# A change to a kernel

A Trainium2 kernel in Tile. Each change is traced through the code before it is run; then its result is given, and at the end why.

## The inputs

From the reference program:

~~~python
D_MODEL = 2048
BATCH = 1
SEQ = 256
DEPTH = 2
N_A_LAYERS = DEPTH // 2
N_B_LAYERS = DEPTH - N_A_LAYERS
SSD_EXPAND = 2
SSD_D_INNER = SSD_EXPAND * D_MODEL
SSD_HEAD_DIM = 64
SSD_N_HEADS = SSD_D_INNER // SSD_HEAD_DIM
SSD_N_GROUPS = 8
SSD_HEADS_PER_GROUP = SSD_N_HEADS // SSD_N_GROUPS
SSD_D_STATE = 128
SSD_CONV_W = 4
SSD_CHUNK = 256
SSD_BC_DIM = SSD_N_GROUPS * SSD_D_STATE
SSD_CONV_DIM = SSD_D_INNER + 2 * SSD_BC_DIM
SSD_IN_DIM = SSD_D_INNER + SSD_CONV_DIM + SSD_N_HEADS
DIL_PATTERNS = ((128, 1), (512, 4), (2048, 16))
DIL_N_GROUPS = len(DIL_PATTERNS)
DIL_HEADS = 8
DIL_HEAD_DIM = 128
DIL_Q_WIDTH = DIL_N_GROUPS * DIL_HEADS * DIL_HEAD_DIM
DIL_OUT_WIDTH = DIL_HEADS * DIL_HEAD_DIM
DIL_IN_DIM = DIL_Q_WIDTH + DIL_OUT_WIDTH
DIL_KV_DIM = 2 * DIL_Q_WIDTH
DIL_BLOCK = 128
DEEPNORM_ALPHA = (2 * DEPTH) ** 0.25
DEEPNORM_BETA = (8 * DEPTH) ** -0.25
LN_EPS = 1e-5
RMS_EPS = 1e-5
kernel_name = "hybrid_yoco_ssd_dilated_alibi_deepnorm"
def setup_inputs(seed: int = 0) -> dict:
    key = jax.random.key(seed)
    ks = jax.random.split(key, 20)
    f32 = jnp.float32
    nA, nB, D = N_A_LAYERS, N_B_LAYERS, D_MODEL
    nrm = lambda k, shp, sc: jax.random.normal(k, shp, f32) * sc
    dt0 = jnp.exp(jax.random.uniform(ks[8], (nA, SSD_N_HEADS), f32,
                                     np.log(1e-3), np.log(1e-1)))
    return {
        "x": nrm(ks[0], (BATCH, SEQ, D), 1.0),
        "c": nrm(ks[1], (BATCH, D), 1.0),
        "ada_w": nrm(ks[2], (DEPTH, D, 3 * D), 0.1 * D ** -0.5),
        "ada_b": nrm(ks[3], (DEPTH, 3 * D), 0.01),
        "ln_g": 1.0 + nrm(ks[4], (DEPTH, D), 0.01),
        "ln_b": nrm(ks[5], (DEPTH, D), 0.01),
        "a_in_w": nrm(ks[6], (nA, D, SSD_IN_DIM), D ** -0.5),
        "a_conv_w": nrm(ks[7], (nA, SSD_CONV_W, SSD_CONV_DIM), SSD_CONV_W ** -0.5),
        "a_conv_b": nrm(ks[9], (nA, SSD_CONV_DIM), 0.01),
        "a_dt_bias": dt0 + jnp.log(-jnp.expm1(-dt0)),
        "a_A_log": jnp.log(jax.random.uniform(ks[10], (nA, SSD_N_HEADS), f32, 1.0, 16.0)),
        "a_D": 1.0 + nrm(ks[11], (nA, SSD_N_HEADS), 0.01),
        "a_norm_g": 1.0 + nrm(ks[12], (nA, SSD_D_INNER), 0.01),
        "a_out_w": nrm(ks[13], (nA, SSD_D_INNER, D), DEEPNORM_BETA * SSD_D_INNER ** -0.5),
        "kv_w": nrm(ks[14], (D, DIL_KV_DIM), D ** -0.5),
        "b_in_w": nrm(ks[15], (nB, D, DIL_IN_DIM), D ** -0.5),
        "b_out_w": nrm(ks[16], (nB, DIL_OUT_WIDTH, D), DEEPNORM_BETA * DIL_OUT_WIDTH ** -0.5),
    }
def setup_inputs(seed=0):
    import zlib
    import numpy as np
    out = dict(_drawn_inputs(seed))
    spreads = {}
    factors = {'ada_b': 6.572, 'ln_g': 4.032, 'ln_b': 3.886, 'a_conv_b': 8.0, 'a_D': 8.0, 'a_norm_g': 8.0}
    for name, (base, spread) in spreads.items():
        noise = np.random.default_rng([zlib.crc32(name.encode()), seed]).standard_normal(out[name].shape)
        drawn = base * np.exp(spread * noise) if base else spread * noise
        out[name] = __import__('jax').numpy.asarray(drawn.astype(out[name].dtype))
    for name, factor in factors.items():
        out[name] = (out[name] * factor).astype(out[name].dtype)
    return out
~~~

## The kernel

This version passes the check below. Parts that the changes do not touch are left out, as marked.

~~~python
from contextlib import ExitStack
import numpy as np
import concourse.bass as bass
import concourse.tile as tile
from concourse import mybir
from concourse._compat import with_exitstack
F32 = mybir.dt.float32
F32R = mybir.dt.float32r
I32 = mybir.dt.int32
AF = mybir.ActivationFunctionType
ALU = mybir.AluOpType
AX = mybir.AxisListType
PSUM = bass.MemoryType.PSUM
DRAM = bass.MemoryType.DRAM
P = 128
L = 256
D = 2048
KT = D // P
DI = 4096
G = 8
HPG = 8
NH = 64
H = 8
NG = 3
ALPHA = 4.0 ** 0.25
EPS = 1e-5
SCALE = 128.0 ** -0.5
NEG = -1.0e30
SLOPES = [2.0 ** (-8.0 * n / 24.0) for n in range(1, 25)]
_SIZES = [("adab", 2 * 3 * 16), ("convw", 48 * 4), ("convb", 48), ("normg", 32),
# ... lines 31 to 35 left out
NPAR = _o
CI, CT, CM, NCONST = 0, 128, 256, 384
CD, CG, NBIAS = 0, 384, 384 + 384 + 256
@with_exitstack
def trunk(ctx, tc, xT, x, c, par, cst, bias, lnrow, ada, wdt, win, wxs, wout, wk, wv, wbin, wbout, out):
    nc = tc.nc
    V, S, T, PO = nc.vector, nc.scalar, nc.tensor, nc.gpsimd
    cons = ctx.enter_context(tc.tile_pool(name="cons", bufs=1))
    wp = ctx.enter_context(tc.tile_pool(name="wp", bufs=3))
    act = ctx.enter_context(tc.tile_pool(name="act", bufs=1))
    sm = ctx.enter_context(tc.tile_pool(name="sm", bufs=2))
    dr = ctx.enter_context(tc.tile_pool(name="dr", bufs=2, space=DRAM))
    mm = ctx.enter_context(tc.tile_pool(name="mm", bufs=4, space=PSUM))
    aux = None
    def bcast(dst, src, off=0):
        nc.sync.dma_start(dst, bass.AP(tensor=src.tensor, offset=src.offset + off,
                                       ap=[[0, P], [1, dst.shape[-1]]]))
    cb_ = cons.tile([P, D], F32, name="cb_")
    NB = OFF["adab"][1]
    adab_ = cons.tile([P, NB], F32, name="adab")
    prm = cons.tile([P, NPAR - NB], F32, name="prm")
    crow = prm[:48, :P + KT]
    nc.scalar.dma_start(crow, c)
    cc = cons.tile([P, NCONST], F32, name="cc")
    def pv(name):
        a, b = OFF[name]
        return prm[:, a - NB:b - NB]
# ... lines 63 to 65 left out
    cons.tile([P, 32], F32, name="pad")
    SHORT, LONG = (16, 16), (0, 0)
    PLACES = ((0, 0), (32, 32), (48, 48), (8, 8), (16, 48), (48, 16), (0, 32), (32, 0), (0, 16), (16, 0), (24, 24), (16, 32))
    def rows(t, b):
        return t.rearrange("(j r) n -> r j n", r=2)[b]
    def load_piece(src):
        raw = wp.tile([P, 1024], F32, name="raw", bufs=6)
        nc.sync.dma_start(raw, src)
        return raw
    def halves_at(off):
        return [wp.tile([P, 1088], F32R, name=n, bufs=4)[:, o:o + 1024] for n, o in zip(("whi", "wlo"), off)]
    def split(raw, into=None, after=None, off=(0, 0)):
        hi, lo = into or halves_at(off)
        copied.append(S.activation(hi, raw, AF.Copy))
        with tc.issue_after(after) if after is not None else ExitStack():
            latest.append(V.tensor_tensor(lo, raw, hi.bitcast(F32), op=ALU.subtract))
        return hi.rearrange("p (k n) -> p k n", k=2), lo.rearrange("p (k n) -> p k n", k=2)
    jobs, latest, copied, pin = [], [], [], [None]
    upcoming, ready, owed = [], [], []
    def settle():
        while owed:
            with tc.issue_after(copied[-1].ins), tc.issue_after(latest[-1].ins):
                owed.pop(0)()
    def first_or(src, q, off=(0, 0)):
        return ready.pop() if ready else split(load_piece(src[q]), off=off)
    def begin_next():
        if upcoming:
            src, q, off = upcoming.pop(0)
            ready.append(split(load_piece(src[q]), off=off))
    def behind_next():
        stack = ExitStack()
        if ready:
            stack.enter_context(tc.issue_after(copied[-1].ins))
            stack.enter_context(tc.issue_after(latest[-1].ins))
        return stack
    def background(n, every=1):
        state[0] += n
        while state[0] >= every and jobs:
            state[0] -= every
            jobs.pop(0)()
    state = [0]
    def cm_piece(src, q, ps, ahi, alo, k0=0, k1=KT, w=None, after=None, ks=(0, 1)):
        hi, lo = w or split(load_piece(src[q]), after=after, off=SHORT)
        for k in ks:
            kt = 2 * q + k
            for n in range(4):
                o = ps[n // 2][:, n % 2, :]
                c_ = slice(n * P, n * P + P)
                first = kt == k0 and n % 2 == 0
                T.matmul(o, hi[:, k, c_], ahi[:, kt, :], start=first, stop=False, skip_group_check=True)
                T.matmul(o, hi[:, k, c_], alo[:, kt, :], start=False, stop=False, skip_group_check=True)
                T.matmul(o, lo[:, k, c_], ahi[:, kt, :], start=False, stop=kt == k1 - 1, skip_group_check=True)
    def acc_pair(pool=None):
        return [(pool or mm).tile([P, 2, L], F32, name="acc") for _ in range(2)]
    def cm_quad(src, ahi, alo, rate=(0, 1), k0=0, off=SHORT):
        ps = acc_pair()
        for q in range(k0 // 2, KT // 2):
            w = first_or(src, q, off)
            if q == KT // 2 - 1:
                begin_next()
            cm_piece(src, q, ps, ahi, alo, k0=k0, w=w)
            background(*rate)
        return ps
    def cm_wide(src, dst, rate=(0, 1), moving=None, later=False, off=SHORT):
        both, high = moving or (lambda kt: xp[:, kt], lambda kt: xhi[:, kt, :])
        ps = acc_pair()
        for q in range(KT // 4):
            w = first_or(src, q, off)
            if q == 1:
                settle()
            if q == KT // 4 - 1:
                begin_next()
            hi, lo = (t.rearrange("p k n -> p (k n)").rearrange("p (k n) -> p k n", k=4) for t in w)
            for k in range(4):
                kt = 4 * q + k
                for n in range(2):
                    T.matmul(ps[n], hi[:, k, n * P:n * P + P], both(kt), start=kt == 0, stop=False,
                             skip_group_check=True)
                for n in range(2):
                    T.matmul(ps[n][:, 0, :], lo[:, k, n * P:n * P + P], high(kt), start=False, stop=kt == KT - 1,
                             skip_group_check=True)
            background(*rate)
        def put():
            for n in range(2):
                S.activation(dst[:, n, :], ps[n][:, 1, :], AF.Copy)
                V.tensor_tensor(dst[:, n, :], ps[n][:, 0, :], dst[:, n, :], op=ALU.add)
        if later:
            owed.append(put)
        else:
            with behind_next():
                put()
    def tiles(ps):
        return [ps[n // 2][:, n % 2, :] for n in range(4)]
    def tm_piece(src, q, ps, ahi, alo, k0=0, k1=KT, w=None):
        tm_mults(q, w or split(load_piece(src[q])), ps, ahi, alo, k0, k1, range(2))
    def tm_mults(q, w, ps, ahi, alo, k0, k1, blocks, cols=slice(0, 512)):
        hi, lo = (t[:, :, cols] for t in w)
        for k in range(2):
            kt = 2 * q + k
            for b in blocks:
                h_, l_ = ahi(kt)[:, b * P:b * P + P], alo(kt)[:, b * P:b * P + P]
                o, part = ps[b][:, cols], cols != slice(0, 512)
                T.matmul(o, h_, hi[:, k, :], start=kt == k0, stop=False, skip_group_check=part)
                T.matmul(o, h_, lo[:, k, :], start=False, stop=False, skip_group_check=part)
                end = T.matmul(o, l_, hi[:, k, :], start=False, stop=kt == k1 - 1, skip_group_check=part)
        return end
    def tm_pair():
        return [mm.tile([P, 512], F32, name="acc") for _ in range(2)]
    def tm_chunk(src, ahi, alo, nk=KT, rate=(0, 1), k0=0, pre=None, split_end=0):
        ps = tm_pair()
        n = nk // 2 - split_end
        for q in range(k0 // 2, n):
            if pre:
                pre(q)
            w = first_or(src, q)
            if q == 1:
                settle()
            if q == nk // 2 - 1:
                begin_next()
            tm_piece(src, q, ps, ahi, alo, k0, nk, w=w)
            background(*rate)
        held = [(q, split(load_piece(src[q]))) for q in range(n, nk // 2)]
        for b in range(2):
            for q, w in held:
                tm_mults(q, w, ps, ahi, alo, k0, nk, (b,))
        return ps
    def split_act(dst_hi, dst_lo, val, hi_engine=None):
        S.activation(dst_hi, val, AF.Copy)
        return V.tensor_tensor(dst_lo, val, dst_hi.bitcast(F32), op=ALU.subtract)
    magic = cons.tile([P, 2], I32, name="magic")
    V.memset(magic, 0x5F3759DF)
    def rsqrt(v, tag):
        y = sm.tile(list(v.shape), F32, name=tag + "y")
        sh = sm.tile(list(v.shape), I32, name=tag + "s")
        V.tensor_scalar(sh, v.bitcast(I32), 1, None, op0=ALU.logical_shift_right)
        V.tensor_tensor(y.bitcast(I32), magic[:, :v.shape[1]], sh, op=ALU.subtract)
        t = sm.tile(list(v.shape), F32, name=tag + "t")
        for _ in range(3):
            V.tensor_tensor(t, y, y, op=ALU.mult)
            V.scalar_tensor_tensor(t, t, -0.5, v, op0=ALU.mult, op1=ALU.mult)
            V.scalar_tensor_tensor(y, t, 1.5, y, op0=ALU.add, op1=ALU.mult)
        return y
    def rsqrt1(v, tag):
        y = sm.tile([P, 1], F32, name=tag + "y", bufs=1)
        t = sm.tile([P, 1], F32, name=tag + "t", bufs=1)
        V.tensor_scalar(y.bitcast(I32), v.bitcast(I32), -0.5, float(0x5F3759DF - (1 << 22) - (1 << 31)),
                        op0=ALU.mult, op1=ALU.add)
        for _ in range(3):
            V.scalar_tensor_tensor(t, y, v, y, op0=ALU.mult, op1=ALU.mult)
            V.scalar_tensor_tensor(y, t, -1.5, y, op0=ALU.add, op1=ALU.mult)
        return y
    KIND = ("shift", "scale", "gate")
    mod = [cons.tile([P, KT, 3], F32, name=f"mod{i}") for i in range(2)]
    gated = [dr.tile([D], F32, name=f"gated{i}", bufs=1) for i in range(2)]
    adab = adab_.rearrange("p (i k j) -> p i k j", i=2, j=3)
    def shift(i, kt):
        return mod[i][:, kt, 0:1]
    def scale(i, kt):
        return mod[i][:, kt, 1:2]
    def ada_load(pool, layer, kind, ct):
        raw = pool.tile([P, D], F32, name="araw", bufs=2)
        nc.sync.dma_start(raw, ada[layer, KIND.index(kind), ct])
        return raw
    def ada_dot(layer, kind, ct, raw):
        j = KIND.index(kind)
        with tc.issue_after(pin[0]) if pin[0] is not None else ExitStack():
            return V.scalar_tensor_tensor(raw, raw, 1.0, cb_, op0=ALU.mult, op1=ALU.mult,
                                   accum_out=mod[layer][:, ct, j:j + 1])
    def ada_bias(layer, kts, kinds):
        m = mod[layer][:, kts, kinds]
        return V.tensor_tensor(m, m, adab[:, layer, kts, kinds], op=ALU.add)
    def gate_out(layer):
        ada_bias(layer, slice(0, KT), slice(2, 3))
        pt = aux.tile([P, 512], F32, name="aux")[:KT, :P]
        T.transpose(pt, mod[layer][:, :, 2], ident)
        row = sm.tile([KT, P], F32, name="row", bufs=1)
        V.tensor_copy(row, pt)
        nc.sync.dma_start(gated[layer].rearrange("(k p) -> k p", p=P), row)
    def queue(pool, cols):
        loaded = [ada_load(pool, *cols[0])]
        def step(i):
            raw = loaded.pop(0)
            if i + 1 < len(cols):
                loaded.append(ada_load(pool, *cols[i + 1]))
            ada_dot(*cols[i], raw)
        jobs.extend(lambda i=i: step(i) for i in range(len(cols)))
    def drain():
        while jobs:
            jobs.pop(0)()
    hp = act.tile([P, 2, KT, L], F32R, name="actT")
    hhi, hlo = hp[:, 0], hp[:, 1]
    slots = ctx.enter_context(tc.tile_pool(name="slots", bufs=1))
    with ExitStack() as cA:
        pa = cA.enter_context(tc.tile_pool(name="pa", bufs=1))
        pxs = cA.enter_context(tc.tile_pool(name="pxs", bufs=2))
        y = [slots.tile([P, 2, 512], F32, name=f"s{g}") for g in range(G)]
        def as_cm(t):
            return t.rearrange("p b n -> p (b n)").rearrange("p (i l) -> p i l", i=4)
        dtT = pa.tile([P, 2, NH], F32, name="dtT")
        vv = pa.tile([P, 128], F32, name="vv")
        cumT = pa.tile([P, 2, NH], F32, name="cumT")
        dec = pa.tile([P, 2, NH], F32, name="dec")
        cumd = dr.tile([64, L], F32, name="cumd", bufs=1)
        with ExitStack() as cS:
            wp1 = cS.enter_context(tc.tile_pool(name="wp1", bufs=2))
            p0 = cS.enter_context(tc.tile_pool(name="p0", bufs=2))
            szt = [p0.tile([P, 2, 512], F32, name="sz") for _ in range(2)]
# ... lines 273 to 277 left out
            def conv(ps, ct, dst):
                w = pv("convw")[:, 4 * ct:4 * ct + 4]
                acc = p0.tile([P, L], F32, name="cacc", bufs=3)
                S.activation(acc, ps, AF.Identity, bias=pv("convb")[:, ct:ct + 1], scale=w[:, 3:4])
                for j in (2, 1, 0):
                    o = 3 - j
                    V.scalar_tensor_tensor(acc[:, o:], ps[:, :L - o], w[:, j:j + 1], acc[:, o:],
                                           op0=ALU.mult, op1=ALU.add)
                S.activation(dst, acc, AF.Silu)
            def bc_conv(g, t):
                for i in range(2):
                    bc[g + i] = p0.tile([P, 2, L], F32, name="bcm", bufs=3)
                    conv(t[2 * i], 32 + g + i, bc[g + i][:, 0, :])
                    conv(t[2 * i + 1], 40 + g + i, bc[g + i][:, 1, :])
            def xs_conv(g, t):
                xs[g] = pxs.tile([P, 4, L], F32, name="xs")
                for i in range(4):
                    conv(t[i], 4 * g + i, xs[g][:, i, :])
            def hh_(kt):
                return hhi[:, kt, :]
            def hl_(kt):
                return hlo[:, kt, :]
            def xs_wide(g):
                xs[g] = pxs.tile([P, 4, L], F32, name="xs")
                for w in range(2):
                    t = xs[g][:, 2 * w:2 * w + 2, :]
                    cm_wide(wxs[2 * g - 4 + w], t, rate=R, moving=(lambda kt: hp[:, :, kt, :], hh_),
                            off=PLACES[2 * g - 4 + w])
                    for n in range(2):
                        conv(t[:, n, :], 4 * g + 2 * w + n, t[:, n, :])
            def product(kind, g, pre=None):
                if kind == "xs" and g > 1:
                    return xs_wide(g)
                src, k0, part = begun.get((kind, g), (None, 0, None))
                if src is None:
                    src = win[{"bc": g // 2, "xs": 4 + g, "z": 6 + g}[kind]]
                if kind == "z":
                    ps = tm_chunk(src, hh_, hl_, rate=R, k0=k0, pre=pre)
                    if g not in sz:
                        sz[g] = p0.tile([P, 2, 512], F32, name="sz")
# ... lines 318 to 322 left out
                    return
                ps = cm_quad(src, hhi, hlo, rate=R, k0=k0, off=BC[g] if kind == "bc" else SHORT)
                t = tiles(ps)
                if part is not None:
# ... lines 327 to 335 left out
            with ExitStack() as c0:
                pe = c0.enter_context(tc.tile_pool(name="pe", bufs=2))
                full = pe.tile([P, P], F32, name="ones", bufs=1)
                V.memset(full, 1.0)
                def warm(n, at, after=None):
                    for _ in range(n):
                        with tc.issue_after(after.ins) if after is not None else ExitStack():
                            after = T.matmul(at[:, 0, :P], full, full, start=True, stop=True)
                    return after
                at = mm.tile([P, 2, L], F32, name="acc")
                last = warm(6, at)
                crow2 = pe.tile([48, P + KT], F32R, name="crow", bufs=1)
                V.tensor_copy(crow2, crow)
                V.tensor_tensor(crow2[32:, :P], crow[32:, :P], crow2[32:, :P].bitcast(F32), op=ALU.subtract)
                with tc.tile_pool(name="ec", bufs=4, space=PSUM) as ec:
                    for n in range(4):
                        cps = ec.tile([P, 512], F32, name="cps")
                        for j in range(4):
                            with tc.issue_after(last.ins):
                                last = T.matmul(cps[:, j * P:j * P + P],
                                                crow2[:, P + 4 * n + j:P + 4 * n + j + 1].to_broadcast([48, P]),
                                                crow2[:, :P], start=True, stop=True)
                        S.activation(cb_[:, 512 * n:512 * n + 512], cps, AF.Silu)
                    last = warm(14, at, last)
                ex = c0.enter_context(tc.tile_pool(name="ex", bufs=4, space=PSUM))
# ... lines 361 to 363 left out
                def fetch():
                    i = len(raws)
                    if i < len(cols):
                        raws.append(ada_load((wp1, pe)[i // 2 % 2], *cols[i]))
                def fetch_x(kt):
                    xts[kt // 2] = pe.tile([P, 2, L], F32, name="xt")
                    (nc.sync if kt else nc.scalar).dma_start(xts[kt // 2], xT[:, kt:kt + 2, :])
                def h_step():
                    _, kind, kt = cols[h_step.i]
                    raw = raws[h_step.i]
                    h_step.i += 1
                    if kind == "scale" and kt % 2 == 0 and 0 < kt < KT - 2:
                        fetch_x(kt + 2)
                    if not kt and kind == "scale":
                        part0 = mod[0][:, 0, 2:3]
                        V.scalar_tensor_tensor(raw[:, :D // 2], raw[:, :D // 2], 1.0, cb_[:, :D // 2], op0=ALU.mult,
# ... lines 380 to 392 left out
                    if kind == "shift":
# ... lines 394 to 397 left out
                        t = pe.tile([P, L], F32, name="htmp")
                        with tc.issue_after(highs[-1]) if 0 < kt < 4 else ExitStack():
                            S.activation(t, xts[kt // 2][:, kt % 2, :], AF.Identity, bias=shift(0, kt),
                                         scale=scale(0, kt))
                        h_step.t, h_step.high = t, S.activation(hhi[:, kt, :], t, AF.Copy)
                        highs.append(h_step.high.ins)
                        late.append(lambda: V.tensor_tensor(hlo[:, kt, :], t, hhi[:, kt, :].bitcast(F32),
                                                            op=ALU.subtract))
# ... lines 406 to 410 left out
                for row in ("b4:0. b6:0. h z2:0. z1:0. b2:0 x1:0 h", "b2:1. x1:1. z1:1. z4:0 h h",
# ... lines 412 to 414 left out
                    for w in row.split():
                        if w == two:
                            n = -2 if sum(o[0] == -2 for o in order) == sum(o[0] == -1 for o in order) else -1
                            order.append((n, sum(o[0] == n for o in order), False))
                        else:
                            order.append((w[:2], int(w[3]), w[-1] == "."))
                order[-5:-5] = [("dt", 0, False), ("dt", 1, False)]
                source = {"dt": wdt, -2: win[0], -1: win[4], **{n: p[0] for n, p in zip(names, begun.values())}}
                pss = {-2: first[0], -1: first[1]}
                pieces = []
                def fetch_piece():
                    if len(pieces) < len(order):
                        k, q, _ = order[len(pieces)]
                        pieces.append(load_piece(source[k][q]))
                def begin_piece(i):
                    pieces.append(wp.tile([P, 1024], F32, name="raw", bufs=6))
                    nc.sync.dma_start(pieces[i][:, :512], source[order[i][0]][order[i][1]][:, :512])
                def end_piece(i):
                    nc.sync.dma_start(pieces[i][:, 512:], source[order[i][0]][order[i][1]][:, 512:])
                begin, done, ended, halves = {}, set(), [], {}
                def plain(i, after):
                    k = order[i][0]
                    begin[k] = 0
                    if k not in pss:
                        pss[k] = acc_pair()
                    for n in range(4):
                        with tc.issue_after(after.ins):
                            after = T.matmul(pss[k][n // 2][:, n % 2, :], pieces[i][:, n * P:n * P + P], plain.t,
                                             start=n % 2 == 0, stop=False, skip_group_check=True)
                    return after
                def high_half(i):
                    halves[i] = halves_at(SHORT)
                    copied.append(S.activation(halves[i][0][:, 512:], pieces[i][:, 512:], AF.Copy))
                def low_half(i):
                    hi, lo = (t[:, 512:] for t in halves[i])
                    latest.append(V.tensor_tensor(lo, pieces[i][:, 512:], hi.bitcast(F32), op=ALU.subtract))
                    halves[i] = [t.rearrange("p (k n) -> p k n", k=2) for t in halves[i]]
                nc.scalar.dma_start(adab_, par[:, :NB])
# ... lines 453 to 485 left out
                with tc.issue_after(latest[-1].ins):
                    pin[0] = late.pop()().ins
                with tc.issue_after(h_step.high.ins), tc.issue_after(pin[0]):
                    high_half(2)
                    low_half(2)
                fetch_piece()
                fetch()
                def dt_piece(q, raw):
                    if q == 0:
                        pss["dt"] = mm.tile([P, 2, L], F32, name="acc")[:, 0, :]
                    pd = pss["dt"]
                    hi, lo = (t.rearrange("p k n -> p (k n)").rearrange("p (k n) -> p k n", n=P) for t in split(raw, off=SHORT))
                    for k in range(8):
                        kt = 8 * q + k
                        T.matmul(pd, hi[:, k, :], hhi[:, kt, :], start=kt == 0, stop=False)
                        T.matmul(pd, hi[:, k, :], hlo[:, kt, :], start=False, stop=False)
                        T.matmul(pd, lo[:, k, :], hhi[:, kt, :], start=False, stop=kt == KT - 1)
                    if q == 0:
                        return
                    row = pe.tile([64, L], F32, name="dtrow", bufs=1)
                    S.activation(row, pd[:64], AF.Identity, bias=pv("dtb")[:64])
                    pt = mm.tile([P, 2, L], F32, name="acc")[:, 0, :128]
# ... lines 508 to 510 left out
                def put_away(k, ps, add):
                    for w in range(2):
                        place = part[k][1][:, w, :] if k[0] == "z" else part[k][1][:, 2 * w:2 * w + 2, :]
                        with tc.issue_after((latest if add else copied)[-1].ins):
                            if add:
                                V.tensor_tensor(place, ps[w], place, op=ALU.add)
                            else:
                                S.activation(place, ps[w], AF.Copy)
                for i, (k, q, ends) in enumerate(order):
# ... lines 520 to 526 left out
                    for j in (i, i + 1):
                        if j < len(order) and j not in halves and order[j][0] != "dt":
                            with tc.issue_after(highs[j // 2 - 1]) if j in (7, 9) else ExitStack():
                                halves[j] = split(pieces[j], after=dots[0] if j == 5 else None,
                                                  off=LONG if str(order[j][0])[0] == "z" else SHORT)
                    while ended:
                        put_away(*ended.pop())
# ... lines 534 to 536 left out
                    z = str(k)[0] == "z"
                    if k in part and k not in begin:
                        begin[k] = 2 * q
                        pss[k] = tm_pair() if z else acc_pair()
# ... lines 541 to 549 left out
                    while h_step.i < min(len(cols), (4, 4, 5, 6, 6, 7, 8, 8)[i] if i < 8 else 4 + (i + 1) * 4 // 7):
                        h_step()
                    while late and h_step.i % 4 == 0:
                        late.pop()()
                while ended:
# ... lines 555 to 557 left out
            aux = cS.enter_context(tc.tile_pool(name="aux", bufs=2, space=PSUM, reuse_waits="tile"))
            aux2 = cS.enter_context(tc.tile_pool(name="aux2", bufs=2, space=PSUM, reuse_waits="tile"))
            px = pe = cS.enter_context(tc.tile_pool(name="px", bufs=2, reuse_waits="tile"))
            R = (1, 10)
            BC = {2: (32, 32), 4: (48, 48), 6: (32, 48)}
            scratch = wp1.tile([P, D], F32, name="araw")
# ... lines 564 to 579 left out
            pc = aux.tile([P, 512], F32, name="aux")[:, :192].rearrange("p (b h) -> p b h", b=3)
            T.matmul(pc[:, 0:2, :], tri, aT, start=True, stop=True)
            T.matmul(pc[:, 2, :], ones, aT[:, 0, :], start=True, stop=True)
            V.tensor_copy(cumT, pc[:, 0:2, :])
            V.tensor_tensor(dec[:, 0, :], pc[:, 2, :], cumT[:, 0, :], op=ALU.subtract)
# ... lines 585 to 587 left out
            pr = aux.tile([P, 512], F32, name="aux")[:64, :L]
# ... lines 589 to 592 left out
            def stage1(g):
                pcb = aux.tile([P, 512], F32, name="aux")[:, :384].rearrange("p (a n) -> p a n", a=3)
                bm, cm_ = bc[g][:, 0, :], bc[g][:, 1, :]
                T.matmul(pcb[:, 0:3:2, :], bm[:, 0:P], cm_, start=True, stop=True)
                T.matmul(pcb[:, 1, :], bm[:, P:L], cm_[:, P:L], start=True, stop=True)
                cb = px.tile([P, 3, P], F32, name="cb")
                V.tensor_tensor(cb[:, 0:2, :], pcb[:, 0:2, :], tri[:, None, :].to_broadcast([P, 2, P]), op=ALU.mult)
                V.tensor_copy(cb[:, 2, :], pcb[:, 2, :])
                segs = []
                for w in range(2):
                    h0 = g * HPG + 4 * w
                    cbc = px.tile([P, 4, 2, P], F32, name="cbc")
                    nc.sync.dma_start(cbc, bass.AP(tensor=cumd.tensor, offset=cumd.offset + h0 * L,
                                                   ap=[[0, P], [L, 4], [P, 2], [1, P]]))
                    seg = px.tile([P, 4, 2, P], F32, name="seg")
# ... lines 608 to 616 left out
                xd = px.tile([P, 2, 512], F32, name="xd", bufs=1)
                for b in range(2):
                    px_ = aux.tile([P, 512], F32, name="aux")
# ... lines 620 to 628 left out
                    if b == 0:
                        xo = px.tile([P, 512], F32, name="xo", bufs=1)
# ... lines 631 to 635 left out
            def stage2(g, segs, xd, cb, xo):
                ss = sm.tile([P, 2], F32, name="ss")
                po = aux.tile([P, 512], F32, name="aux")
                T.matmul(po, cb[:, 2, :], xo, start=True, stop=True)
                V.tensor_tensor(xo.rearrange("p (h e) -> p h e", h=HPG), po.rearrange("p (h e) -> p h e", h=HPG),
                                dec[:, 1, g * HPG:(g + 1) * HPG, None].to_broadcast([P, HPG, 64]), op=ALU.mult)
                V.tensor_tensor(y[g][:, 1, :], xo, y[g][:, 1, :], op=ALU.add)
                for b in range(2):
                    py = aux2.tile([P, 512], F32, name="py")
                    for hh in range(HPG):
                        e_ = slice(64 * hh, 64 * hh + 64)
                        for t_ in (slice(0, 64), slice(64, 128)):
                            T.matmul(py[t_, e_], segs[hh // 4][:, hh % 4, b, t_], xd[:, b, e_], start=True, stop=True)
                    V.tensor_tensor(y[g][:, b, :], py, y[g][:, b, :], op=ALU.add)
                    V.tensor_tensor(y[g][:, b, :], y[g][:, b, :], sz[g][:, b, :], op=ALU.mult)
                    S.activation(py, y[g][:, b, :], AF.Square, accum_out=ss[:, b:b + 1])
                ms = sm.tile([P, 2], F32, name="ms")
                V.tensor_scalar(ms, ss, 1.0 / 512, EPS, op0=ALU.mult, op1=ALU.add)
                return rsqrt(ms, "a")
            def stage3(g, rs):
                for b in range(2):
                    S.activation(y[g][:, b, :], y[g][:, b, :], AF.Copy, scale=rs[:, b:b + 1])
            def firsts(kind, g):
                if kind == "xs" and g > 1:
                    return [(wxs[2 * g - 4 + w], 0, PLACES[2 * g - 4 + w]) for w in range(2)]
                src, k0, _ = begun.get((kind, g), (None, 0, None))
                if src is None:
                    src = win[{"bc": g // 2, "xs": 4 + g, "z": 6 + g}[kind]]
                return [(src, k0 // 2, LONG if kind == "z" else BC[g] if kind == "bc" else SHORT)]
            for g in range(G - 1):
                for kind in ("bc",) * (g % 2) + ("xs", "z"):
# ... lines 667 to 683 left out
            def last_scores(q):
                if q == 2:
                    stage3(G - 2, rs)
                    st1.extend(stage1(G - 1))
            def y_tiles(g):
                for i in range(4):
                    ct = 4 * g + i
                    if i % 2 == 0:
                        pt = aux.tile([P, 512], F32, name="aux").rearrange("p (i l) -> p i l", i=2)
                    for b in range(2):
                        T.transpose(pt[:, i % 2, b * P:b * P + P], y[g][:, b, i * P:i * P + P], ident)
                    w = pv("normg")[:, ct:ct + 1]
                    hi, lo = (t.rearrange("p (r j) -> p r j", r=2) for t in y_to(ct))
                    by_parity = pt[:, i % 2, :].rearrange("p (j r) -> p r j", r=2)
                    S.activation(hi, by_parity, AF.Copy, scale=w)
                    V.scalar_tensor_tensor(lo, by_parity, w, hi.bitcast(F32), op0=ALU.mult, op1=ALU.subtract)
            y_first = []
            def y_to(ct):
                if ct < 4:
                    return [t[:, ct, :] for t in y_first]
                return yhi[ct // 16][:, ct % 16, :], ylo[ct // 4][:, ct % 4, :]
            def last_product(q):
                last_scores(q)
                if q == 5:
                    y_first.extend(pxs.tile([P, 4, L], F32R, name="xs") for _ in range(2))
                    y_tiles(0)
# ... lines 710 to 712 left out
        aux = ctx.enter_context(tc.tile_pool(name="auxb", bufs=2, space=PSUM, reuse_waits="tile"))
        pn = cA.enter_context(tc.tile_pool(name="pn", bufs=1, reuse_waits="tile"))
        yp = act.tile([P, 2, KT, L], F32R, name="actT")
        yhi = [yp[:, 0], yp[:, 1]]
        ylo = {g: pn.tile([P, 4, L], F32R, name=f"ylo{g}") for g in (1, 2, 3, 4, 7, 5, 6)}
        def y_ahead(q):
            if q % 2 == 0 and q // 2 + 1 < G:
                y_tiles(q // 2 + 1)
        pu = ctx.enter_context(tc.tile_pool(name="pu", bufs=1, side="right"))
        u = [pu.tile([P, D], F32, name=f"u{b}") for b in range(2)]
        st = [sm.tile([P, 5, 6], F32, name=f"st{b}", bufs=1) for b in range(2)]
        def residual(n, ps, b, gate_, xres, c=None):
            c = c or slice(512 * n, 512 * n + 512)
            V.tensor_tensor(gate_[1], ps, gate_[0], op=ALU.mult)
            V.scalar_tensor_tensor(u[b][:, c], xres, ALPHA, gate_[1], op0=ALU.mult, op1=ALU.add)
            V.bn_stats(st[b][:, n, :], u[b][:, c])
        def moments(b, k, diag=None):
            mv = sm.tile([P, 2], F32, name=f"e{b}mv", bufs=1)
            V.bn_aggr(mv, st[b][:, 0:k, :])
            if diag is not None:
                V.tensor_scalar(diag, ident, mv[:, 0:1], -1.0, op0=ALU.mult, op1=ALU.mult)
            ve = sm.tile([P, 1], F32, name=f"e{b}ve", bufs=1)
            V.tensor_scalar(ve, mv[:, 1:2], EPS, 0.5, op0=ALU.add, op1=ALU.mult)
            r = rsqrt1(ve, f"e{b}")
            nb = sm.tile([P, 1], F32, name=f"e{b}nb", bufs=1)
            V.scalar_tensor_tensor(nb, mv[:, 0:1], -1.0, r, op0=ALU.mult, op1=ALU.mult)
            return r, nb
# ... lines 740 to 742 left out
        def normalise(b, c0_, c1_):
            (r, nb), cs_ = norm[b], slice(c0_, c1_)
            if c1_ <= 256 if b == 0 and c0_ < 512 else b == 0 or c1_ <= 512:
                S.activation(u[b][:, cs_], u[b][:, cs_], AF.Identity, bias=nb, scale=r)
            else:
                V.tensor_scalar(u[b][:, cs_], u[b][:, cs_], r, nb, op0=ALU.mult, op1=ALU.add)
        def first_weights(q):
            if q % 3 == 2 and q < 12:
                i = q // 3
                into = [slots.tile([P, 1024], F32R, name=f"s{2 * i + j}") for j in range(2)]
                first_v.append(split(load_piece(wv[2 * (i % 2)][i // 2]), into=into))
# ... lines 754 to 756 left out
        for n in range(4):
            ps = tm_chunk(wout[n], lambda kt: y_to(kt)[0], lambda kt: y_to(kt)[1],
                          nk=2 * KT, rate=(1, 4) if n else (1, 2),
                          pre={0: y_ahead, 3: first_weights}.get(n), split_end=4 if n == 3 else 0)
            if n == 0:
# ... lines 762 to 767 left out
            if n in (0, 3):
                spare = (slots.tile([P, 1024], F32, name="s0") if n == 0 else
                         pn.tile([P, D], F32, name="araw", bufs=2))
            gt = spare[:, 0:512]
            bcast(gt, gated[0], 512 * n)
            for b in range(2):
                xr = pn.tile([P, 512], F32, name="xr") if b else spare[:, 512:1024]
# ... lines 775 to 780 left out
    xp = act.tile([P, KT, 2, L], F32R, name="actT")
    xhi, xlo = xp[:, :, 0, :], xp[:, :, 1, :]
    pb = ctx.enter_context(tc.tile_pool(name="pb", bufs=1))
    hx, lx = (lambda kt: xhi[:, kt, :]), (lambda kt: xlo[:, kt, :])
    def x_tile(kt, blocks=(0, 1)):
        c_ = slice(P * blocks[0], P * blocks[-1] + P)
        pt = aux.tile([P, 512], F32, name="aux")[:, :L]
        for b in blocks:
            T.transpose(pt[:, b * P:b * P + P], u[b][:, kt * P:kt * P + P], ident)
        t = pl.tile([P, L], F32, name="xtmp")
        g_, b_ = pv("lng")[:, kt:kt + 1], pv("lnb")[:, kt:kt + 1]
        S.activation(xhi[:, kt, c_], pt[:, c_], AF.Identity, bias=b_, scale=g_)
        V.tensor_scalar(t[:, c_], pt[:, c_], g_, b_, op0=ALU.mult, op1=ALU.add)
        return V.tensor_tensor(xlo[:, kt, c_], t[:, c_], xhi[:, kt, c_].bitcast(F32), op=ALU.subtract)
    def x_quad(b):
        pt = aux.tile([P, 512], F32, name="aux").rearrange("p (k n) -> p k n", k=4)
        t = pl.tile([P, 4, P], F32, name="xq", bufs=1)
        c_ = slice(P * b, P * b + P)
        ln = [(pv("lng")[:, kt:kt + 1], pv("lnb")[:, kt:kt + 1]) for kt in range(4)]
        for kt in range(4):
            T.transpose(pt[:, kt, :], u[b][:, kt * P:kt * P + P], ident)
        for kt, (g_, b_) in enumerate(ln):
            S.activation(xhi[:, kt, c_], pt[:, kt, :], AF.Identity, bias=b_, scale=g_)
        for kt, (g_, b_) in enumerate(ln):
# ... lines 805 to 810 left out
    def place(i, shape):
        return slots.tile(shape, F32, name=f"s{i}") if i < 8 else pb.tile(shape, F32, name=f"b{i}")
    def evict_v(hq, g, ps):
        vt[hq, g] = place(3 * hq + g if hq == 0 else 9 + g, [P, 2, 512])
        with behind_next():
            for b in range(2):
                S.activation(vt[hq, g][:, b, :], ps[b], AF.Copy)
    with ExitStack() as cL:
        pl = cL.enter_context(tc.tile_pool(name="pl", bufs=3))
        vps = [tm_pair(), tm_pair()]
        def high(i, b):
            for k in range(2):
                kt = 2 * (i // 2) + k
                for w in first_v[i]:
                    T.matmul(vps[i % 2][b], hx(kt)[:, b * P:b * P + P], w[:, k, :], start=kt == 0 and w is first_v[i][0],
                             stop=False)
        def low(i, b):
            for k in range(2):
                T.matmul(vps[i % 2][b], lx(2 * (i // 2) + k)[:, b * P:b * P + P], first_v[i][0][:, k, :], start=False,
                         stop=False)
        end, _ = x_quad(0)
        with tc.issue_after(end.ins):
            for n in range(1, 4):
                normalise(0, 512 * n, 512 * n + 512)
        for i in range(4):
            high(i, 0)
        for i in range(4):
            if i == 2:
# ... lines 839 to 842 left out
        for i in range(4):
            high(i, 1)
            if i == 2:
                x_tile(4)
# ... lines 847 to 859 left out
        R = (1, 2)
        pin[0] = latest[-1].ins
        with tc.issue_after(tile4.ins):
            state[0] = 0
            queue(pl, cols1[11:])
            jobs.append(lambda: gate_out(1))
            upcoming.extend((wk[2 * (2 * g + hq) + w], 0, PLACES[6 * hq + 2 * g + w])
                            for hq in range(2) for g in range(NG) for w in range(2))
            upcoming.extend((wv[1 + 2 * g], 0, LONG) for g in range(NG))
            evict_v(0, 2, tm_chunk(wv[4], hx, lx, rate=R))
            for hq in range(2):
                for g in range(NG):
                    kv[hq, g] = place(3 + 3 * hq + g, [P, 4, L])
                    for w in range(2):
                        cm_wide(wk[2 * (2 * g + hq) + w], kv[hq, g][:, 2 * w:2 * w + 2, :], rate=R, later=True,
                                off=PLACES[6 * hq + 2 * g + w])
            for g in range(NG):
                evict_v(1, g, tm_chunk(wv[1 + 2 * g], hx, lx, rate=R))
            drain()
            late = latest[-1].ins
        ada_bias(1, slice(0, KT), slice(0, 2))
        for kt in range(KT):
            t = pl.tile([P, L], F32, name="htmp")
            S.activation(t, xhi[:, kt, :].bitcast(F32), AF.Identity, bias=shift(1, kt), scale=scale(1, kt))
            V.scalar_tensor_tensor(t, xlo[:, kt, :].bitcast(F32), scale(1, kt), t, op0=ALU.mult, op1=ALU.add)
            split_act(xhi[:, kt, :], xlo[:, kt, :], t)
    cQ = ctx.enter_context(ExitStack())
    pc2 = cQ.enter_context(tc.tile_pool(name="pc2", bufs=2))
    aux2 = ctx.enter_context(tc.tile_pool(name="aux3", bufs=2, space=PSUM))
    bs = pc2.tile([P, NBIAS], F32, name="bs", bufs=1)
    nc.sync.dma_start(bs, bias)
    dmat = bs[:, CD:CD + 384]
    gmask = bs[:, CG:CG + 640]
    R = (0, 1)
    def fetch(n):
        if n % 2 == 0:
            t = pc2.tile([P, 1024], F32, name="pT", bufs=1)
            lnr[n] = [t[:, 512 * j:512 * j + 512] for j in range(2)]
        else:
            lnr[n] = [pc2.tile([P, 512], F32, name=f"sc{j}", bufs=1) for j in range(2)]
        for j in range(2):
            bcast(lnr[n][j], lnrow, j * D + 512 * n)
    def weigh(n, b, i):
        if b == 1 and i == 0 and n < 3:
            fetch(n + 1)
        cs_ = slice(512 * n, 512 * n + 512)
        with tc.issue_after(late):
            V.tensor_tensor(u[b][:, cs_], u[b][:, cs_], lnr[n][i], op=(ALU.mult, ALU.add)[i])
    lnr = {}
    state[0] = 0
    jobs.append(lambda: fetch(0))
    jobs.extend(lambda n=n, b=b, i=i: weigh(n, b, i) for n in range(4) for i in range(2) for b in range(2))
    def queries(hq):
        qq = [pc2.tile([P, 4, L], F32, name=f"q{g}") for g in range(NG)]
        upcoming.extend([(wbin[2 * (2 * g + hq) + w], 0, SHORT) for g in range(NG) for w in range(2)][1:])
        for g in range(NG):
            for w in range(2):
                cm_wide(wbin[2 * (2 * g + hq) + w], qq[g][:, 2 * w:2 * w + 2, :], rate=(1, 1),
                        later=(g, w) != (NG - 1, 1))
        return qq
    def attend(hq, qq):
        for i in range(4):
            h = 4 * hq + i
            pT = pc2.tile([P, 4, 2, P], F32, name="pT", bufs=1)
            bi = pc2.tile([P, 640], F32, name="bi", bufs=1)
            for g, c_ in enumerate((slice(0, 384), slice(384, 512), slice(512, 640))):
                V.scalar_tensor_tensor(bi[:, c_], dmat if g == 0 else dmat[:, P:2 * P], SLOPES[g * H + h], gmask[:, c_],
                                       op0=ALU.mult, op1=ALU.add)
            for b in range(2):
                sc = pc2.tile([P, 512], F32, name=f"sc{b}", bufs=1)
                pq = aux.tile([P, 512], F32, name="aux")
                qb = slice(b * P, b * P + P)
                T.matmul(pq[:, 0:L], qq[0][:, i, qb], kv[hq, 0][:, i, :], start=True, stop=True)
                for g in range(1, NG):
                    T.matmul(pq[:, (g + 1) * P:(g + 2) * P], qq[g][:, i, qb], kv[hq, g][:, i, qb], start=True, stop=True)
                two = "p (a n) -> p a n"
                bias_b = (bi[:, P:640].rearrange(two, a=2) if b == 0 else
                          bass.AP(tensor=bi.tensor, offset=bi.offset, ap=[bi.ap[0], [384, 2], [1, 256]]))
                V.scalar_tensor_tensor(sc.rearrange(two, a=2), pq.rearrange(two, a=2), SCALE, bias_b,
                                       op0=ALU.mult, op1=ALU.add)
                nm = sm.tile([P, 1], F32, name="nm")
                V.tensor_reduce(nm, sc, axis=AX.X, op=ALU.max, negate=True)
                den = sm.tile([P, 1], F32, name="den")
                S.activation(sc, sc, AF.Exp, bias=nm, accum_out=den)
                V.reciprocal(den, den)
                V.tensor_scalar(sc, sc, den, None, op0=ALU.mult)
                pp = aux2.tile([P, 512], F32, name="po")
                for k in range(4):
                    T.transpose(pp[:, k * P:k * P + P], sc[:, k * P:k * P + P], ident)
                pp = pp.rearrange("p (k n) -> p k n", k=4)
                S.activation(pT[:, 0:2, b, :], pp[:, 0:2, :], AF.Copy)
                V.tensor_copy(pT[:, 2:4, b, :], pp[:, 2:4, :])
            po = aux2.tile([P, 512], F32, name="po")[:, :L]
            head = slice(i * P, i * P + P)
            for b in range(2):
                T.matmul(po, vt[hq, 0][:, b, head], pT[:, b].rearrange("p b n -> p (b n)"), start=b == 0, stop=False)
            for g in range(1, NG):
                for b in range(2):
                    T.matmul(po[:, b * P:b * P + P], vt[hq, g][:, b, head], pT[:, g + 1, b, :], start=False,
                             stop=g == NG - 1 and b == 1)
            V.tensor_copy(qq[0][:, i, :], po)
    oghi, oglo = ([slots.tile([P, 4, L], F32R, name=f"s{2 * hq + i}") for hq in range(2)] for i in range(2))
    def z_gate(hq, qq):
        for w in range(2):
            c_ = slice(2 * w, 2 * w + 2)
            z = qq[1][:, c_, :]
            cm_wide(wbin[2 * (6 + hq) + w], z, rate=(1, 2))
            S.activation(z, z, AF.Silu)
            V.tensor_tensor(z, qq[0][:, c_, :], z, op=ALU.mult)
            gate_end[:] = [split_act(oghi[hq][:, c_, :], oglo[hq][:, c_, :], z).ins]
    held, gate_end = [], []
    def hold(i, into=None):
        raw = load_piece(wbout[2 + i // 4][i % 4])
        if i >= 4:
            part = raw.rearrange("p (k n) -> p k n", k=2)[:, :, 256:]
            with tc.issue_after(gate_end[0]):
                V.tensor_tensor(part, part, gcol[:, None, :].to_broadcast([P, 2, 256]), op=ALU.mult)
        held.append(split(raw, into=into))
    def hold_in(i, k):
        j = 4 + 2 * i + k
        if j < 12:
            return (slots if j < 8 else pb).tile([P, 1024], F32R, name=("s" if j < 8 else "b") + str(j))
        if i == 5:
            return pc2.tile([P, 1024], F32R, name="q2")
        return pc2.tile([P, 1024], F32R, name=("bs", "pT")[k], bufs=1)
# ... lines 985 to 989 left out
    gcol = pc2.tile([P, 512], F32, name="sc1", bufs=1)[:, :256]
    bcast(gcol, gated[1], D - 256)
    jobs.extend(lambda i=i: hold(i, [hold_in(i, k) for k in range(2)]) for i in range(4))
    for hq in range(2):
        z_gate(hq, qs[hq])
    drain()
    gl = act.tile([P, 2, 2, D], F32, name="actT")
    gt, lnt = gl[:, 0], gl[:, 1]
    og = (lambda kt: oghi[kt // 4][:, kt % 4, :]), (lambda kt: oglo[kt // 4][:, kt % 4, :])
    def join(n, ps, b, i=None, c0=0, c1=512):
        c = slice(512 * n + c0, 512 * n + c1)
        residual(n if i is None else i, ps, b, (gt[:, 0, c], gt[:, 1, c]), u[b][:, c], c)
    def scaled(b, c):
        V.tensor_tensor(u[b][:, c], u[b][:, c], lnt[:, 0, c], op=ALU.mult)
    chunk = [slice(512 * n, 512 * n + 512) for n in range(4)]
    for n in range(2):
        ps = tm_chunk(wbout[n], *og, nk=H)
# ... lines 1007 to 1019 left out
    ps = [tm_pair() for _ in range(2)]
    def last(b, n, cols=slice(0, 512), into=None):
        for q in range(4):
            end = tm_mults(q, held[4 * n + q], into or ps[n], *og, 0, H, (b,), cols)
        return end
    def store(b, c):
        nc.sync.dma_start(rows(out, b)[:, c], u[b][:, c])
    diag = pc2.tile([P, 512], F32, name="sc0", bufs=1)[:, :P]
    eps, sd = sm.tile([P, 1], F32, name="nm"), sm.tile([P, 1], F32, name="den")
# ... lines 1029 to 1032 left out
    def weighed(b, part):
        V.scalar_tensor_tensor(u[b][:, rest], u[b][:, rest], ALPHA, part, op0=ALU.mult, op1=ALU.add)
        V.bn_stats(st[b][:, 4, :], u[b][:, rest])
    def root(b, between):
        mv, ve, y, t = (sm.tile([P, n], F32, name=f"e{b}{k}", bufs=1) for n, k in ((2, "mv"), (1, "ve"), (1, "y"), (1, "t")))
        V.bn_aggr(mv, st[b])
        S.activation(sd, mv[:, 1:2], AF.Sqrt, bias=eps)
        step = between(mv)
        with tc.issue_after(step.ins) if step is not None else ExitStack():
            V.tensor_scalar(ve, mv[:, 1:2], EPS, -0.5, op0=ALU.add, op1=ALU.mult)
        V.reciprocal(y, sd)
        V.scalar_tensor_tensor(t, y, ve, y, op0=ALU.mult, op1=ALU.mult)
        return mv, y, V.scalar_tensor_tensor(y, t, 1.5, y, op0=ALU.add, op1=ALU.mult)
# ... lines 1046 to 1051 left out
    nb0 = sm.tile([P, 1], F32, name="e0nb", bufs=1)
# ... lines 1053 to 1058 left out
    halves = [ps[1], [None, aux2.tile([P, 512], F32, name="po")]]
# ... lines 1060 to 1063 left out
    cen = [(aux if n < 2 else aux2).tile([P, 512], F32, name="aux" if n < 2 else "po") for n in range(3)]
    def plus(n, end):
        with tc.issue_after(end.ins):
            return T.matmul(cen[n], ident, u[1][:, chunk[n]], start=True, stop=False, skip_group_check=n == 2)
    def centre(n, cols=slice(0, 512)):
        c = slice(512 * n + cols.start, 512 * n + cols.stop)
        return T.matmul(cen[n][:, cols], diag, lnt[:, 0, c], start=False, stop=True, skip_group_check=n == 2)
    def between(mv):
        V.tensor_scalar(diag, ident, mv[:, 0:1], -1.0, op0=ALU.mult, op1=ALU.mult)
        return V.scalar_tensor_tensor(u[1][:, chunk[3]], u[1][:, chunk[3]], mv[:, 0:1], lnt[:, 0, chunk[3]],
                                      op0=ALU.subtract, op1=ALU.mult)
# ... lines 1075 to 1089 left out
def _cm(v):
    return v.reshape(-1, P).T
def _pieces(w, ncol=512, k=2):
    K_, N_ = w.shape
    a = w.reshape(K_ // (P * k), k, P, N_ // ncol, ncol)
    return np.ascontiguousarray(a.transpose(3, 0, 2, 1, 4)).reshape(N_ // ncol, K_ // (P * k), P, k * ncol)
def _dt(w):
    a = np.zeros((2, 8, P, P), w.dtype)
    a[..., :64] = w.reshape(2, 8, P, 64)
    return a.transpose(0, 2, 1, 3).reshape(2, P, 1024)
# ... lines 1100 to 1104 left out
    def put(name, a):
        par[:a.shape[0], OFF[name][0]:OFF[name][1]] = a
# ... lines 1107 to 1126 left out
    def mask(delta, win_, dil):
        return np.where((delta >= 0) & (delta % dil == 0) & (delta <= win_), 0.0, NEG)
# ... lines 1129 to 1143 left out
def kernel(**inputs):
# ... lines 1145 to 1148 left out
    laid = _layout(**{k: np.asarray(v) for k, v in inputs.items()})
    nc = _bacc.Bacc("TRN2", target_bir_lowering=False, num_devices=1)
    arrays, args = {}, {}
    for name, a in laid.items():
        a = np.ascontiguousarray(a)
        arrays[f"in_{name}"] = a
        args[name] = nc.dram_tensor(f"in_{name}", a.shape, _mybir.dt.from_np(a.dtype), kind="ExternalInput").ap()
    out = nc.dram_tensor("out", (L, D), _mybir.dt.float32, kind="ExternalOutput").ap()
# ... lines 1157 to 1161 left out
~~~

## The check

Each version is built for the chip and then run in the instruction-level simulator with its race detector on. The run must end, and the outputs must be finite and agree with the reference within bounds. A version can fail by a data race, a semaphore race, a deadlock, NaN or inf, wrong values, a read of memory that it has not written, or a refusal by the build. The simulator fills memory that was never written with NaN and refuses most reads of bytes that still belong to an earlier tile. Tile gives a tile its slot at its first write; tiles of one tag take their slots in the order in which the code first writes them, while other ready work may be reordered; a deadlock over slots is found when the kernel is built.

## Change 1, to the kernel above

~~~diff
--- before.py
+++ after.py
@@ -126,7 +126,7 @@
             cm_piece(src, q, ps, ahi, alo, k0=k0, w=w)
             background(*rate)
         return ps
-    def cm_wide(src, dst, rate=(0, 1), moving=None, later=False, off=SHORT):
+    def cm_wide(src, dst, rate=(0, 1), moving=None, later=False, off=SHORT, turn=(0, 1, 2, 3)):
         both, high = moving or (lambda kt: xp[:, kt], lambda kt: xhi[:, kt, :])
         ps = acc_pair()
         for q in range(KT // 4):
@@ -138,12 +138,11 @@
             hi, lo = (t.rearrange("p k n -> p (k n)").rearrange("p (k n) -> p k n", k=4) for t in w)
             for k in range(4):
                 kt = 4 * q + k
-                for n in range(2):
-                    T.matmul(ps[n], hi[:, k, n * P:n * P + P], both(kt), start=kt == 0, stop=False,
-                             skip_group_check=True)
-                for n in range(2):
-                    T.matmul(ps[n][:, 0, :], lo[:, k, n * P:n * P + P], high(kt), start=False, stop=kt == KT - 1,
-                             skip_group_check=True)
+                for i in turn:
+                    n, half = i % 2, (hi, lo)[i // 2][:, k, i % 2 * P:i % 2 * P + P]
+                    T.matmul(ps[n] if i < 2 else ps[n][:, 0, :], half, (both if i < 2 else high)(kt),
+                             start=kt == 0 and i < 2,
+                             stop=kt == KT - 1 and i == [j for j in turn if j % 2 == n][-1], skip_group_check=True)
             background(*rate)
         def put():
             for n in range(2):
@@ -915,7 +914,7 @@
         for g in range(NG):
             for w in range(2):
                 cm_wide(wbin[2 * (2 * g + hq) + w], qq[g][:, 2 * w:2 * w + 2, :], rate=(1, 1),
-                        later=(g, w) != (NG - 1, 1))
+                        later=(g, w) != (NG - 1, 1), turn=(0, 1, 3, 2) if hq else (0, 2, 3, 1))
         return qq
     def attend(hq, qq):
         for i in range(4):
~~~

### Trace

1. The hunks, in order.
- Hunk 1: `cm_wide` gains `turn=(0, 1, 2, 3)`. No buffer is touched.
- Hunk 2: the two `for n in range(2)` matmul loops become one loop over `turn`. It writes the PSUM tiles `ps[0]`, `ps[1]` (pool `mm`, tag `acc`, bufs=4, each [128, 2, 256] fp32), reads `hi`/`lo` (tags `whi`/`wlo`) and `both(kt)`/`high(kt)`, and recomputes `start` and `stop`.
- Hunk 3: `queries(hq)` passes `turn=(0, 1, 3, 2)` for hq=1 and `(0, 2, 3, 1)` for hq=0. It affects the products put into `qq[g]` (tags `q0`..`q2`).

2. Decoding of `i`. `i % 2 * P` parses as `(i % 2) * P`.
- i=0: n=0, `hi[:, k, 0:128]`, output `ps[0]` whole, moving `both(kt)`.
- i=1: n=1, `hi[:, k, 128:256]`, output `ps[1]` whole, `both(kt)`.
- i=2: n=0, `lo[:, k, 0:128]`, output `ps[0][:, 0, :]`, `high(kt)`.
- i=3: n=1, `lo[:, k, 128:256]`, output `ps[1][:, 0, :]`, `high(kt)`.
These are the four original matmuls with the same operands and shapes. `w` is 1024 wide, split k=4, so 256 columns per k; slices stay in bounds. No new operand, allocation, wait or engine appears.

3. Bank geometry. Each `ps[n]` holds 2 × 256 × 4 B = 2048 B per partition, one whole bank, on all 128 partitions since M=128. Columns 0..255 take hi·xhi and lo·xhi; columns 256..511 take hi·xlo. `put` adds the two: `S.activation(dst[:, n, :], ps[n][:, 1, :], AF.Copy)` then `V.tensor_tensor(dst[:, n, :], ps[n][:, 0, :], dst[:, n, :], op=ALU.add)`. `ps[0]` and `ps[1]` are both live, hence in different banks.

4. Default `turn`, used by `xs_wide`, the `wk` loop and `z_gate`. Does it reproduce the old flags? At kt=0, `start=kt == 0 and i < 2` holds for i=0, 1 and not for i=2, 3, as before. For `stop`: n=0 gives `[0, 2][-1] = 2`, n=1 gives `[1, 3][-1] = 3`, so at kt=15 the two `lo` matmuls carry it. The issue order is 0, 1, 2, 3. These callers emit the instruction stream they emitted before.

5. hq=1, `turn=(0, 1, 3, 2)`. Is each bank's first write the `start` one?
- kt=0: i=0 starts `ps[0]`, i=1 starts `ps[1]`, i=3 adds to `ps[1][:, 0, :]`, i=2 adds to `ps[0][:, 0, :]`.
- kt=7: all four have `start=False` and add.
- kt=15: n=0 gives `[0, 2][-1] = 2`, n=1 gives `[1, 3][-1] = 3`; `stop` is on each bank's last write.
Per bank the sequence is hi then lo for every kt. The sums are those of the old code.

6. hq=0, `turn=(0, 2, 3, 1)`, bank of `ps[0]`. At kt=0, i=0 writes all 512 columns with `start=True`, then i=2 adds into columns 0..255. At kt=15, `[0, 2][-1] = 2` puts `stop` on i=2. This bank is right.

7. hq=0, bank of `ps[1]`, kt=0. The sequence is i=3, then i=1.
- i=3: `start = (0 == 0 and 3 < 2) = False`. It writes `lo[:, 0, 128:256]ᵀ · xhi[:, 0, :]` into columns 0..255 of a bank this group has not started.
- i=1: `start=True`, all 512 columns.
Do they land in this order? The Trainium skill ("PSUM — Partial Sum Buffer") states that matmuls start and complete in program order, so PSUM writes land in issue order; Tile tracks the write-after-write on the tile and keeps the two in traced order. The same page states that a `first_mm` matmul clears the written-bits of the bank and overwrites its output elements. So whatever i=3 left in columns 0..255 is replaced by hi·xhi. The lo·xhi term of kt=0 is lost.

8. What does i=3 at kt=0 meet in the bank? The slot is one of four `acc` slots, last used by earlier products, most recently the `tm_chunk(wv[1 + 2 * g], ...)` pairs of [128, 512] and then the earlier `cm_wide` calls. Those wrote all 512 columns on all partitions, so the written-bits are set and the data finite. A matmul without `first_mm` adds where the bit is set. So i=3 accumulates onto bytes that the previous `acc` tile left and that the new `ps[1]` has never written. No NaN arises from it: the old data is finite and i=1 overwrites it. The question left is whether the simulator counts this accumulate as a read: it refuses reads of bytes that still belong to an earlier tile and it follows the written-bits, and here the bits say add, so the old tile's contents enter the sum. TensorE has no PSUM read port, and the Trainium skill does not say how such an accumulate is classed.

9. hq=0, later trips. At kt=1..14, i=3 and i=1 both have `start=False` with bits set by i=1 of kt=0, so both add. At kt=15, n=1 gives `[3, 1][-1] = 1`, and `stop` sits on the last write, i=1. Only kt=0 is damaged, in each of the six calls (g=0..2, w=0..1), for `dst[:, 1, :]`, heads 1 and 3 of each group.

10. Size of the lost term. `split` sets `lo = raw - hi`, with `hi` the F32R rounding of `raw`. The mantissa width of F32R is not given; the Trainium skill does not say. With about 11 or 12 kept bits, `lo` is near 2⁻¹² to 2⁻¹³ of a weight. One k-tile of 16 contributes a quarter of the root-sum-square, so the query error is near 3e-5 to 6e-5 relative. It passes through scores of order 1, the softmax, `b_out_w` scaled by 0.5, and the gate `gated[1]`, and is then added to `ALPHA * u`, where `ln_g` is near 4. The error at the output is likely below 1e-6 relative. The bounds are not printed, but so small an error would hardly exceed them on its own.

11. Flags. The out-of-order first write carries `skip_group_check=True`, so the group check is off for i=3 and i=1 alike. Tile gives `ps[1]` its slot at i=3, after `ps[0]` at i=0; the order of first writes within tag `acc` is unchanged, and the waits on the earlier tile's readers attach to that first write. With `later=True`, two pairs are live at most, four slots, as before: no slot deadlock. Readers in `put` depend on all writes of the tile, so no race on the bank appears. The call site of `queries` (lines 985 to 989) is left out; `qs[hq]` for hq in 0, 1 is used by `z_gate`.

12. Weighing. The default order and the hq=1 order are sound. For hq=0 the fault is on every schedule: `ps[1]`'s first write, i=3 at kt=0, lacks `start`. First in time is the accumulate onto the earlier `acc` tile's bytes with bits set (step 8); second is the lost lo·xhi term (step 7), which step 10 finds very small. The forecast is a refusal at that accumulate as a read of another tile's data, in the first `cm_wide` of `queries(0)`. If the simulator lets the accumulate through, the outcome turns on the tolerance, with a pass somewhat more likely than wrong values.

Verdict before the run: it reads memory that it has not written, or goes out of bounds (chance of passing: 33 in 100).

### Result

The version read memory that it had not written, or went out of bounds.

~~~text
RuntimeError: Attempt to read data for psum tensor acc_9376 (id: 215) accessed memory that's potentially conflicting with
  - acc_8968 (line 172, id: 210)
~~~

## Trying a fix

Steps 7 and 8 found it: acc_9376 (id 215) is `ps[1]`, which `i=3` adds into before its start. acc_8968 (line 172, id 210) is a `tm_pair` tile that held the slot. A repair must let the full-bank `i=1` write first at `kt == 0`.

~~~diff
--- before.py
+++ after.py
@@ -139,5 +139,5 @@
             for k in range(4):
                 kt = 4 * q + k
-                for i in turn:
+                for i in turn if kt else sorted(turn, key=lambda i: i // 2):
                     n, half = i % 2, (hi, lo)[i // 2][:, k, i % 2 * P:i % 2 * P + P]
                     T.matmul(ps[n] if i < 2 else ps[n][:, 0, :], half, (both if i < 2 else high)(kt),
~~~

At `kt == 0` the stable sort gives (0, 1, 2, 3) for hq=0 and leaves the other orders unchanged, so each bank opens with its full-width start. Every later trip keeps `turn`, and `stop` at kt=15 still follows it. No term is lost and no slot is added. The remaining risk is a second fault hidden behind the refusal, such as a scheduling effect of the new order; that seems small. Chance of passing: 94 in 100.

The patched version passed the check.

The run confirms that the stable sort at `kt == 0` cures the fault, in the simulator only; it was not run on a chip. It adds no wait. It gives up the order `(0, 2, 3, 1)` on the first of 16 trips for hq=0. "A repair must let the full-bank `i=1` write first" is too strong: by the PSUM rules, `start` on `i=3` with `i=1` unflagged would also give the right sum. No other printed call passes such an order.

## Why change 1 failed

The rule that decides the case is in the Trainium skill ("PSUM — Partial Sum Buffer"): a matmul without `first_mm` adds wherever the written-bit is set. That the simulator counts such an add as a read of the earlier tile comes from the message. Before the change, each bank's `lo` matmul followed its own `start` matmul.

On a chip the stale sum itself would vanish, since i=1 overwrites it. That overwrite also discards the kt=0 lo·xhi term, with no error raised.

The trace in hindsight. Steps 7 and 8 decided it, and both hold. The result settles the doubt of step 8: the simulator treats that add as a read and refuses it. The run also got past the build, which bears out step 11 on the slots.

Step 10 rested on a guessed F32R mantissa width and unprinted bounds; its error estimate is not run. Its "scores of order 1" is unsupported too: with `ln_g` near 4 and `kv_w` drawn at `D ** -0.5`, the keys are likely near 4, so the scores may be larger. Step 12's "first `cm_wide` of `queries(0)`" rested on the left-out call site and remains likely, not shown. The second fault, the lost term of step 7, is absent from the patched version.

To carry over. When matmuls that accumulate into one PSUM bank are reordered and `start` is tied to a fixed index, list the first-trip order per bank for every permutation passed in, and check that the `start` matmul is that bank's first write.
